# A change to a kernel

A Trainium2 kernel in Tile. Each change is traced through the code before it is run; then its result is given, and at the end why.

## The inputs

From the reference program:

~~~python
D_MODEL = 1024
BATCH = 1
SEQ = 1024
DEPTH = 2
DEC_BATCH = 8
DEC_SEQ = 4
PAST_LEN = 8192
PAGE_SIZE = 128
HEAD_DIM = 64
N_HEADS = D_MODEL // HEAD_DIM
N_GLA = (5 * N_HEADS) // 16
N_RET = (5 * N_HEADS) // 16
N_RWKV = N_HEADS - N_GLA - N_RET
MIX_WIDTH = N_HEADS * HEAD_DIM
RWKV_W = N_RWKV * HEAD_DIM
GLA_DK = HEAD_DIM // 2
GLA_K = N_GLA * GLA_DK
GLA_V = N_GLA * HEAD_DIM
RET_W = N_RET * HEAD_DIM
LORA_W = max(32, int(round(1.8 * D_MODEL ** 0.5 / 32)) * 32)
LORA_A = max(32, int(round(1.8 * D_MODEL ** 0.5 / 32)) * 32)
LORA_G = max(32, int(round(0.6 * D_MODEL ** 0.8 / 32)) * 32)
GLA_LORA = 16
GLA_GATE_NORM = 16.0
CHUNK = 64
D_FF = ((8 * D_MODEL // 3 + 127) // 128) * 128
CONV_W = 3
ALPHA = (2 * DEPTH) ** 0.25
BETA = (8 * DEPTH) ** -0.25
RWKV_GN_EPS = 64e-5
LN_EPS = 1e-5
RMS_EPS = 1e-6
ROPE_BASE = 10000.0
RWKV_SIZES = (RWKV_W, RWKV_W, RWKV_W, LORA_W, LORA_A, LORA_G)
RWKV_COLS = sum(RWKV_SIZES)
GLA_COLS = sum(GLA_SIZES)
~~~

The reference program's inputs, by name, type and shape:

~~~text
x_prompt: float32 [1, 1024, 1024]
x_sample: float32 [8, 4, 1024]
state_rwkv: float32 [2, 8, 6, 64, 64]
state_shift: float32 [2, 8, 1440]
state_gla: float32 [2, 8, 5, 32, 64]
state_ret: float32 [2, 8, 5, 64, 64]
state_conv: float32 [2, 8, 2, 5632]
w_in: float32 [2, 1024, 3696]
rwkv_mu: float32 [2, 1440]
rwkv_w0: float32 [2, 384]
rwkv_bw: float32 [2, 64, 384]
rwkv_a0: float32 [2, 384]
rwkv_ba: float32 [2, 64, 384]
rwkv_bg: float32 [2, 160, 384]
rwkv_kk: float32 [2, 384]
rwkv_ka: float32 [2, 384]
rwkv_rk: float32 [2, 6, 64]
rwkv_lnw: float32 [2, 384]
rwkv_lnb: float32 [2, 384]
gla_bgk: float32 [2, 16, 160]
gla_bgk_b: float32 [2, 160]
gla_norm_w: float32 [2, 64]
w_out: float32 [2, 1024, 1024]
ln1_g: float32 [2, 1024]
ln1_b: float32 [2, 1024]
ln2_g: float32 [2, 1024]
ln2_b: float32 [2, 1024]
ffn_up: float32 [2, 1024, 5632]
ffn_conv_w: float32 [2, 3, 5632]
ffn_conv_b: float32 [2, 5632]
ffn_down: float32 [2, 2816, 1024]
~~~

## The kernel

This version passes the check below. Parts that the changes do not touch are left out, as marked.

~~~python
import math
from contextlib import ExitStack
import numpy as np
import concourse.bass as bass
import concourse.tile as tile
from concourse import mybir
from concourse._compat import with_exitstack
F32 = mybir.dt.float32
F32R = mybir.dt.float32r
I32 = mybir.dt.int32
AF = mybir.ActivationFunctionType
ALU = mybir.AluOpType
PSUM = bass.MemoryType.PSUM
# ... lines 14 to 17 left out
KD = D // P
# ... lines 19 to 37 left out
TT = [(t // 3, (t % 3) * P, P) for t in range(6)] + [(2, NS, P), (2, NS + P, P), (2, 0, NS)]
# ... lines 39 to 56 left out
class Event:
    def set(self, at=0.0):
        self.time = max(Event.clock(), at)
    time = None
class Stream:
    def __init__(self, gen):
        self.gen, self.ready, self.wait = gen, 0.0, None
    def at(self):
# ... lines 65 to 68 left out
        elif w is not None and w():
            self.ready, self.wait = 0.0, None
        return None if self.wait is not None else self.ready
    def step(self, clock):
        x = next(self.gen, self)
        if x is self:
            return False
        if isinstance(x, At):
            self.ready = x
        elif isinstance(x, (int, float)):
            self.ready = clock() + x
        else:
            self.wait = x
        return True
class Model:
    TABLE = {AF.Exp: "e", AF.Tanh: "e", AF.Ln: "l", AF.Gelu_apprx_tanh: "g"}
    def __init__(self):
        self.busy = {e: [(-1.0, 0.0)] for e in ("V", "A", "G", "SP")}
        self.writes, self.reads, self.before, self.floor = {}, {}, {}, {}
        self.bus, self.pe, self.table, self.order = 0.0, 0.0, None, []
    @staticmethod
    def region(ap):
        dims = list(ap.ap)
        size, rows = dims[0]
        if size <= 0:
            size, rows = 1 << 30, 1
        p0, f0 = divmod(ap.offset, size)
        last = sum(s * (n - 1) for s, n in dims[1:])
        return p0, p0 + rows, f0, f0 + last + 1
    @staticmethod
    def dram(ap):
        return 0, 1, ap.offset, ap.offset + sum(s * (n - 1) for s, n in ap.ap) + 1
    def box(self, ap):
        return ap.tensor.name, (self.dram if ap.space == DRAM else self.region)(ap)
# ... lines 103 to 105 left out
    def ready(self, *aps):
        t = 0.0
        for ap in aps:
            n, r = self.box(ap)
            t = max(t, self.latest(self.writes.get(n, {}), r))
        return At(t)
    def idle(self, name):
        return max([self.floor.get(name, 0.0)] + list(self.reads.get(name, {}).values()) + list(self.writes.get(name, {}).values()))
    def deps(self, out, ins):
        t = self.ready(*ins)
        n, r = self.box(out)
        t = max(t, self.floor.get(n, 0.0), self.latest(self.reads.get(n, {}), r), self.latest(self.writes.get(n, {}), r))
        if n in self.before:
            t = max(t, self.idle(self.before[n]))
        return t
    def done(self, out, ins, end, seen):
        for ap in ins:
            n, r = self.box(ap)
            d = self.reads.setdefault(n, {})
            d[r] = max(d.get(r, 0.0), end)
        n, r = self.box(out)
        for d in (self.writes.setdefault(n, {}), self.reads.get(n, {})):
            for q in [q for q in d if r[0] <= q[0] and q[1] <= r[1] and r[2] <= q[2] and q[3] <= r[3]]:
                del d[q]
        self.writes[n][r] = seen
    def place(self, e, at, dur):
        b = self.busy[e]
        i = len(b)
        while i > 1 and b[i - 1][0] >= at:
            i -= 1
        while True:
            t = max(at, b[i - 1][1])
            if i == len(b) or t + dur <= b[i][0]:
                b.insert(i, (t, t + dur))
# ... lines 140 to 143 left out
    def cost(self, e, op, out, ins, func):
        n = int(np.prod(out.shape[1:]))
        m = max([n] + [int(np.prod(i.shape[1:])) for i in ins])
        if e == "V":
            if op == "tensor_tensor_scan":
                o = 2 * m / 960 + 0.05
            elif op in ("tensor_scalar", "tensor_copy"):
                o = m / 1920 + 0.065
            else:
                o = m / 960 + 0.065
            return o, o + 0.15
        if e == "A":
            o = m / 1200 + 0.055
            return o, o + 0.15
        if op == "memset":
            return 0.04, 0.15
        if op == "tensor_copy":
            return m / 960 + 0.12, m / 960 + 0.2
        o = m * 2.34 / 1000 + 0.06
        return o, o + 0.1
    def add(self, e, op, ins_, out, ins, func):
        at = self.deps(out, ins)
        if op == "dma_start":
            kb = int(np.prod(out.shape)) * 4 / 1024
            q = "SP" if e == "SP" else e
            t = self.place(q, at, 0.4 if q == "SP" else 0.06)
            self.bus = max(self.bus, t) + kb / 190
            end = max(t + 1.9, self.bus) + 0.3
            self.done(out, ins, end, end)
        else:
            o, seen = self.cost(e, op, out, ins, func)
            t = self.place(e, at, o)
            if func in self.TABLE and self.TABLE[func] != self.table:
                self.table = self.TABLE[func]
                seen += 1.28
            self.done(out, ins, t + seen, t + seen)
        self.order.append((e, t, ins_))
        return t
    def matmul(self, out, lhsT, rhs, at, dur):
        t = max(at, self.deps_pe(out, (lhsT, rhs)))
        self.done(out, (lhsT, rhs), t + dur + 0.05, t + dur + 0.25)
        return t
    def deps_pe(self, out, ins):
        t = self.ready(*ins)
        n, r = self.box(out)
        t = max(t, self.floor.get(n, 0.0), self.latest(self.reads.get(n, {}), r))
        if n in self.before:
            t = max(t, self.idle(self.before[n]))
        return t
class Timed:
    def __init__(self, model, engine, name):
        self.model, self.engine, self.name = model, engine, name
    def __getattr__(self, op):
        call = getattr(self.engine, op)
        def traced(*args, **kw):
            ins = call(*args, **kw)
            aps = [a for a in list(args) + list(kw.values()) if isinstance(a, bass.AP)]
            func = next((a for a in args if isinstance(a, AF)), None)
            self.model.add(self.name, op, ins, aps[0], aps[1:], func)
            return ins
        return traced
class Pool:
    def __init__(self, model, pool, bufs, since):
        self.model, self.pool, self.bufs, self.since, self.tags = model, pool, bufs, since, {}
    def tile(self, shape, dtype, tag=None, name=None, bufs=None, **kw):
        key = tag or name
        if tag is not None:
            kw["tag"] = tag
        if bufs is not None:
            kw["bufs"] = bufs
        t = self.pool.tile(shape, dtype, name=name, **kw)
        n = t.tensor.name
        h = self.tags.setdefault(key, [])
        b = bufs or self.bufs
        if len(h) >= b:
            self.model.before[n] = h[-b]
        elif self.since:
            self.model.floor[n] = self.since
        h.append(n)
        return t
    def slot(self, tag, bufs=None, ahead=1):
        h, b = self.tags.get(tag, []), bufs or self.bufs
        return At(max([self.model.idle(n) for n in h[len(h) - b:len(h) - b + ahead] if len(h) >= b] or [self.since]))
def late(*times):
    return At(max(times))
class Tensor:
    def __init__(self, tc, engine, model):
        self.tc, self.engine, self.model, self.t, self.last, self.posts = tc, engine, model, 0.0, None, []
        Event.clock = self.clock
    def clock(self):
        return self.t
    def order(self, ins, out, lhsT, rhs, dur):
        ins = ins.ins
        if self.last is not None:
            self.tc.add_manual_dep(ins, self.last.name, mybir.DependencyInfo(mybir.DependencyClass.NoSync, mybir.DependencyReason.DATA),
                                   reason="order of the tensor engine")
        self.last = ins
        self.t = self.model.matmul(out, lhsT, rhs, self.t, dur) + dur
    def after(self, ins, prev):
        if prev is not None:
            self.tc.add_manual_dep(ins.ins, prev.ins.name, mybir.DependencyInfo(mybir.DependencyClass.NoSync, mybir.DependencyReason.DATA),
                                   reason="order of the engine")
        return ins
    def matmul(self, out, lhsT, rhs, start, stop):
        cols = int(np.prod(rhs.shape[1:]))
        dur = 2 * max(0.03, cols * 2 / 2400 + 0.006) if rhs.dtype == F32 else cols / 2400 + 0.0135
        self.order(self.engine.matmul(out, lhsT, rhs, start=start, stop=stop), out, lhsT, rhs, dur)
    def transpose(self, out, in_, identity):
        self.order(self.engine.transpose(out, in_, identity), out, in_, identity, 0.11)
    def post(self, at, do):
        self.posts.append((max(self.t, at) if isinstance(at, At) else self.t + at, len(self.posts), do))
    def flush(self, until):
        for p in sorted(p for p in self.posts if p[0] <= until):
            self.posts.remove(p)
            p[2]()
    def run(self, streams, filler):
        streams = list(streams)
        while streams:
            self.flush(self.t)
            ready = [s for s in streams + filler if s.at() is not None and s.ready <= self.t + 0.02]
            if not ready:
                t = [s.ready for s in streams + filler if s.at() is not None] + [p[0] for p in self.posts]
                self.t = max(self.t, min(t)) + 0.001
                continue
            s = ready[0]
            if not s.step(self.clock):
                (streams if s in streams else filler).remove(s)
@with_exitstack
def step_kernel(ctx: ExitStack, tc: tile.TileContext, xT, wA, wB, wO, wU, wD, pp, pb, lora, bg, bgk, shT, cvT, srw, sgl, srt,
                cst, rot, yT, o_rwp, o_shp, o_glp, o_rtp, o_cvp, o_rws, o_gls, o_rts, depth=DEPTH):
    nc = tc.nc
    M = Model()
    V, A, G, SP = (Timed(M, e, n) for e, n in ((nc.vector, "V"), (nc.scalar, "A"), (nc.gpsimd, "G"), (nc.sync, "SP")))
    TE = Tensor(tc, nc.tensor, M)
    run, ready = TE.run, M.ready
    def pool(name, bufs=1, space=None, stack=ctx, side=None):
        kw = {} if space is None else {"space": space}
        if side is not None:
            kw["side"] = side
        return Pool(M, stack.enter_context(tc.tile_pool(name=name, bufs=bufs, reuse_waits="tile", **kw)), bufs, TE.t)
    cp = pool("cp")
    xp = pool("xp")
    wp = pool("wp")
    dp = pool("dp", 1, DRAM)
    pg = pool("pg", 3, PSUM)
    cs = cp.tile([P, NCS], F32, name="cs")
    def C(name, rows=P, r0=0):
        o, w = CS[name]
        return cs[r0:r0 + rows, o:o + w]
    ident = C("id")
    def eps(i, rows=P):
        o = CS["eps"][0] + i
        return cs[:rows, o:o + 1]
    def split(dst_h, dst_l, src, le=None):
        return A.copy(dst_h, src), (le or G).tensor_tensor(dst_l, src, dst_h.bitcast(F32), ALU.subtract)
    def weight(ap, k, c, per, name, pl=None, bufs=WBUFS):
        out = []
        for a in range(0, k, per):
            n = per * c
            raw = wp.tile([P, 640], F32, tag="wr", name=f"{name}r{a}", bufs=RAW)[:, :n]
            lo = (pl or wp).tile([P, 512 if pl else 640], F32R, tag="wl", name=f"{name}l{a}", bufs=bufs)[:, :n]
            h = (pl or wp).tile([P, 512 if pl else 640], F32R, tag="wh", name=f"{name}h{a}", bufs=bufs)[:, :n]
            SP.dma_start(raw.rearrange("p (a b) -> p a b", a=per), ap[:, a:a + per])
# ... lines 307 to 309 left out
    class Feed:
        def __init__(self, pieces, name):
            self.pieces, self.name, self.raw, self.parts, self.freed, self.ends = pieces, name, [], [], 0, {}
        def load(self, upto):
            while len(self.raw) < min(upto, len(self.pieces)):
                ap = self.pieces[len(self.raw)]
                _, a, b = ap.shape
                raw = wp.tile([P, 640], F32, tag="wr", name=f"{self.name}r{len(self.raw)}", bufs=RAW)[:, :a * b]
                SP.dma_start(raw.rearrange("p (a b) -> p a b", a=a), ap)
                self.raw.append(raw)
        def fill(self):
            while len(self.parts) < min(len(self.pieces), self.freed + WBUFS):
                i = len(self.parts)
                self.load(i + 1)
                _, a, b = self.pieces[i].shape
                lo = wp.tile([P, 640], F32R, tag="wl", name=f"{self.name}l{i}", bufs=WBUFS)[:, :a * b]
                h = wp.tile([P, 640], F32R, tag="wh", name=f"{self.name}h{i}", bufs=WBUFS)[:, :a * b]
                le = "V" if i >= len(self.pieces) - 32 and i % 2 else "G"
                self.ends["A"], self.ends[le] = split(h, lo, self.raw[i], V if le == "V" else G)
                self.parts.append([(h[:, k * b:(k + 1) * b], lo[:, k * b:(k + 1) * b]) for k in range(a)])
# ... lines 330 to 333 left out
        def at(self, first, k):
# ... lines 335 to 339 left out
    def rsqrt(pl, x, mul, add):
        r, n = x.shape
        v, y, t = (pl.tile([P, 12], F32, tag=f"nw{i}", name=f"nw{i}", bufs=2)[:r, :n] for i in range(3))
        V.tensor_scalar(v, x, mul, add, ALU.mult, ALU.add)
        V.tensor_scalar(t.bitcast(I32), v.bitcast(I32), 1, None, ALU.logical_shift_right)
        V.tensor_scalar(y.bitcast(I32), t.bitcast(I32), -1.0, float(0x5f3759df), ALU.mult, ALU.add)
        for _ in range(3):
            V.tensor_tensor(t, y, y, ALU.mult)
            V.scalar_tensor_tensor(t, t, -0.5, v, ALU.mult, ALU.mult)
            V.scalar_tensor_tensor(y, t, 1.5, y, ALU.add, ALU.mult)
        return y
    def mm3(ps, lh, ll, rh, rl, first, last):
        TE.matmul(ps, lh, rh, start=first, stop=False)
        TE.matmul(ps, lh, rl, start=False, stop=False)
        TE.matmul(ps, ll, rh, start=False, stop=last)
# ... lines 355 to 358 left out
    def gemm_ch(w, xs, n, name):
        ps = pg.tile([P, 512], F32, tag="g", name=name)[:, :NB[n][1]]
        xh, xl, _ = xs[n]
# ... lines 362 to 364 left out
    def gemm_steps(feed, first, xs, n, name, free):
        yield late(pg.slot("g"), feed.at(first, 0), ready(xs[n][0][:, 0], xs[n][1][:, 0]))
        ps = pg.tile([P, 512], F32, tag="g", name=name)[:, :NB[n][1]]
        xh, xl, _ = xs[n]
        for k in range(KD):
            if k:
                yield late(feed.at(first, k), ready(xh[:, k], xl[:, k]))
# ... lines 372 to 382 left out
    def x_block(n, pl, feed=None):
        o, w = NB[n]
        hl = xtiles("x", n)
        xs.append(hl)
        raws = []
        for k in range(0, KD, 2):
            raw = pl.tile([P, 2, 384], F32, tag="ra" if k < 6 else "bk", name="x0t", bufs=3 if k < 6 else BK)[:, :, :w]
            for a, b in ((k, k + 1), (k + 1, k + 2)) if n == k == 0 else ((k, k + 2),):
                SP.dma_start(raw[:, a - k:b - k], xT[a:b, :, o:o + w].rearrange("k p t -> p k t"))
                raws.append((a, b, raw[:, a - k:b - k]))
# ... lines 393 to 400 left out
    for l in range(depth):
        last = l == depth - 1
        lstk = ExitStack()
        lp = pool(f"lp{l}", 1, stack=lstk)
# ... lines 405 to 409 left out
        rq = pool(f"rq{l}", 1, stack=rstk)
        rp = pool(f"rp{l}", stack=rstk) if l == 0 else None
        pz = pool(f"pz{l}", 1, PSUM, stack=rstk)
        pm = pool(f"pm{l}", 2, PSUM, stack=rstk)
        MS = [2, 0, 1] + [3 + 3 * j + i for j in range(NPAIR) for i in (1, 0, 2)]
        feed = Feed([wA[l, m][:, a:a + 4] for _ in NB for m in MS for a in (0, 4)] +
                    [wB[l, gi][:, a:a + 2] for gi in range(7) for a in (0, 2, 4, 6)] +
                    [wO[l, m][:, a:a + 4] for _ in NB for m in range(KD) for a in (0, 4)], "wi")
        q = A if l else SP
# ... lines 419 to 435 left out
        if l == 0:
            SP.dma_start(cs, cst)
# ... lines 438 to 441 left out
        V.tensor_scalar(dv[:, 0:12], ppt[:, PP_MU:PP_MU + 12], -1.0, 1.0, ALU.mult, ALU.add)
        V.tensor_scalar(dv[:, 12:18], ppt[:, PP_W0:PP_W0 + 6], 0.5, None, ALU.mult)
        V.tensor_scalar(dv[:, 18:21], ppt[:, PP_KA:PP_KA + 3], 0.5, None, ALU.mult)
        V.tensor_scalar(dv[:, 21:24], ppt[:, PP_KA:PP_KA + 3], -0.5, 1.0, ALU.mult, ALU.add)
# ... lines 446 to 448 left out
        def shifted(ps, n, m, dst, rows=P):
            W = NB[n][1]
# ... lines 451 to 468 left out
            V.scalar_tensor_tensor(dst, ps[:rows], dvc(m, rows), t, ALU.mult, ALU.add)
        def log_gates(n, gk):
            yield ready(gk[32:48])
            z = rq.tile([P, 480], F32, tag="rn", name="z").rearrange("p (i c) -> p i c", i=3)
            tts = [t for t in range(9) if TT[t][0] == n]
            zp = pg.tile([P, 512], F32, tag="g", name="zp")
            for i, tt in enumerate(tts):
                _, o, rows = TT[tt]
                zt = zp[:rows, i * 160:(i + 1) * 160]
                TE.matmul(zt, gk[32:48, o:o + rows], bgkt[32:48], start=True, stop=True)
            for i, tt in enumerate(tts):
                rows = TT[tt][2]
                V.tensor_tensor(z[:rows, i], zp[:rows, i * 160:(i + 1) * 160], pbt[:rows, PB_BGK:PB_BGK + 160], ALU.add)
            es = [wp.tile([P, GW], F32, tag="ev", name="e", bufs=2).rearrange("p (i c) -> p i c", i=2) for _ in range(2)]
# ... lines 483 to 486 left out
            for r, a, b, e in rg:
                A.activation(e[:r], e[:r], AF.Ln, bias=eps(3, r))
                V.scalar_tensor_tensor(z[:r, a:b], z[:r, a:b], 0.0, e[:r], ALU.min, ALU.subtract)
                SP.dma_start(tokd[tts[a]:tts[b - 1] + 1, :r, 640:800].rearrange("i p c -> p i c"), z[:r, a:b])
        def removal_key(n, j, k):
            o, W = NB[n]
            rn = rq.tile([P, 480], F32, tag="rn", name="rn")[:, :W]
# ... lines 494 to 501 left out
            TE.post(ready(rn), lambda: (SP.dma_start(rkvd[:, 2, j, o:o + W], rn), stored(n)))
        PLACE = (0, 1, 3)
        shifted_in = [Event() for _ in NB]
# ... lines 505 to 516 left out
        def group_a(n):
            o, W = NB[n]
            later, due = [], At(0)
            for q, m in enumerate(MS):
                j, i = divmod(m - 3, 3)
                ps = yield from gemm_steps(feed, 2 * (n * NA + q), xs, n, f"pa{m}_{n}", True)
                key = m == 2 or m > 3 and i == 1
                if key:
                    yield from rest_of(later, due)
                    later, due = [], At(0)
                t = rq.tile([P, 384], F32, tag="kn" if key else "mx", name="mx", bufs=1 if key else 2)[:, :W]
                if m < 3:
# ... lines 529 to 532 left out
                    else:
                        A.activation(t[:rows], t[:rows], AF.Tanh, scale=0.5)
                        V.tensor_scalar(t[:rows], t[:rows], 0.5, 0.5, ALU.mult, ALU.add)
                    TE.post(ready(t[:rows]), lambda m=m, t=t[:rows]: (SP.dma_start(shd[m, :t.shape[0], o:o + W], t), stored(n)))
                    if m == 2:
                        A.copy(t[32:48], ps[32:48])
                else:
                    shifted(ps, n, m, t)
                    TE.post(ready(t), lambda p=PLACE[i], j=j, t=t: (SP.dma_start(rkvd[:, p, j, o:o + W], t), stored(n)))
# ... lines 542 to 547 left out
                if key:
                    later.append(log_gates(n, t) if m == 2 else removal_key(n, j, t))
# ... lines 550 to 552 left out
        def pq(name):
            return pz.tile([P, 512], F32, tag="q", name=name)
        class Batch:
            pass
        def rwkv_front(s):
# ... lines 558 to 562 left out
            s.sh = [rp.tile([P, 2, P], F32, tag="sh", name="sh", bufs=3)[:, :, :W], rp.tile([32, P], F32, tag="sg", name="sg", bufs=3)[:, :W]]
            SP.dma_start(s.sh[0], shd[0:2, :, cols].rearrange("i p t -> p i t"))
            SP.dma_start(s.sh[1], shd[2, :32, cols])
            x = rp.tile([P, 3, NPAIR, P], F32, tag="x", name="x", bufs=XB)[:, :, :, :W]
            SP.dma_start(x.rearrange("p i j t -> p (i j) t"), rkvd[:, 0:3].rearrange("p i j t -> p (i j) t")[:, :, cols])
            r, k, kkn = (x[:, i] for i in range(3))
            s.v = tmp("v", bufs=2)[:, :, :W]
            SP.dma_start(s.v, rkvd[:, 3, :, cols])
            s.ra, s.bk = tmp("ra", 256, 3), tmp("bk", 256, BK)
            s.p = rp.tile([P, 390], F32, tag="pt", name="pt", bufs=3)[:, 0:NPAIR * s.g * (s.t + 1)].rearrange("p (j c t) -> p j c t", j=NPAIR, c=s.g)
# ... lines 573 to 582 left out
            yield late(ready(s.sh[0]), pm.slot("m", ahead=2))
            zw, za = (pmt(n)[:, 0:NPAIR * W].rearrange("p (j t) -> p j t", j=NPAIR) for n in ("zw", "za"))
            for i, z in enumerate((zw, za)):
                for j in range(NPAIR):
                    hs = slice(i * 64, i * 64 + 64)
                    TE.matmul(z[:, j], lorat[hs, j * P:(j + 1) * P], s.sh[0][hs, 0], start=True, stop=True)
# ... lines 589 to 593 left out
            V.tensor_scalar(L, L, -0.5 * EXPM05, -0.5 * EXPM05, ALU.mult, ALU.add)
            mask = C("scan")[:, 0:NS] if s.smp else C("scan")[:, NS:NS + P]
            for j in range(NPAIR):
                V.tensor_tensor_scan(L[:, j], mask, L[:, j], 0.0, ALU.mult, ALU.add)
# ... lines 598 to 606 left out
            V.scalar_tensor_tensor(ta, ta, 1.0, kkn, ALU.add, ALU.mult)
# ... lines 608 to 613 left out
        def rwkv_gram(s):
            W = s.W
# ... lines 616 to 625 left out
            else:
                g5 = s.gm.rearrange("p j (c h t) -> p j c h t", c=2, h=2)
                for j0, j1 in ((0, 2), (2, 3)):
                    for h in range(2):
# ... lines 630 to 635 left out
                        yield pm.slot("m")
            yield from rwkv_solve(s)
        def rwkv_tok(s):
# ... lines 639 to 642 left out
            yield late(ready(s.v), pm.slot("m"))
# ... lines 644 to 652 left out
            yield pm.slot("m")
            if s.smp:
# ... lines 655 to 658 left out
                yield late(ready(s.rk), pm.slot("m"))
            else:
                for j0, j1 in ((0, 2), (2, 3)):
# ... lines 662 to 666 left out
                    yield late(ready(s.rk), pm.slot("m"))
# ... lines 668 to 671 left out
        def rwkv_solve(s):
# ... lines 673 to 684 left out
            def solve():
                for g, x in pieces(gd):
                    SP.dma_start(x, g)
                TE.post(ready(gd), rows)
            def rows():
                N = rq.tile([P, 1024], F32, tag="S", name="N")[:4 * ns]
                SP.dma_start(N, gd.unsqueeze(1).to_broadcast([ns, 4, 1024]))
                N = N.rearrange("p (s t) -> p s t", t=32)
                U = rp.tile([P, 8, 32], F32, tag="U", name="U")[:4 * ns]
                G.tensor_copy(U.rearrange("p s t -> p (s t)"), C("unit", 4 * ns))
                for i in range(31):
# ... lines 696 to 699 left out
                    V.tensor_tensor(U[:, 0:nr, i + 1:32], U[:, 0:nr, i + 1:32], tm, ALU.add)
                TE.post(ready(U), lambda: back(U))
            def back(U):
                for g in range(4):
                    SP.dma_start(ud.rearrange("q (r g t) -> q g r t", g=4, t=32)[:, g], U[g:4 * ns:4])
                TE.post(ready(ud), join)
            def join():
                for g, x in pieces(ud):
                    SP.dma_start(g, x)
# ... lines 709 to 711 left out
        def rwkv_merge(s):
# ... lines 713 to 719 left out
                TE.matmul(ps[0:32, i * 32:(i + 1) * 32], g[0:32, 64:96], ident[0:32, 0:32], start=True, stop=True)
            A.copy(x11[0:32], ps[0:32, :384])
            yield ready(x11[0:32])
            ps = pq("tps")
            for i, g in enumerate(gs):
                TE.matmul(ps[32:64, i * 32:(i + 1) * 32], g[0:32, 96:P], x11[0:32, i * 32:(i + 1) * 32], start=True, stop=True)
            A.copy(x11[32:64], ps[32:64, :384])
            yield ready(x11[32:64])
            ps = pq("ups")
            for i, g in enumerate(gs):
                TE.matmul(ps[0:32, i * 32:(i + 1) * 32], x11[32:64, i * 32:(i + 1) * 32], g[32:64, 96:P], start=True, stop=True)
            A.copy(s.gm[0:32].rearrange("p j (c t) -> p j c t", t=P)[:, :, :, 96:P],
                   ps[0:32, :384].rearrange("p (j c t) -> p j c t", j=NPAIR, c=4))
            yield ready(s.sh[0], s.sh[1])
            rwkv_gate(s)
        def rwkv_gate(s):
            gp = pq("gp")
            TE.matmul(gp[:s.W, 0:384], s.sh[0][:, 1], bgt[:, 0], start=True, stop=False)
            TE.matmul(gp[:s.W, 0:384], s.sh[1], bgt[0:32, 1], start=False, stop=True)
            s.gc = rp.tile([P, 384], F32, tag="gc", name="gc")[:s.W]
            A.copy(s.gc, gp[:s.W, 0:384])
        def rwkv_core(Cn, gmc, savc, state, update, ysd):
            C2, w = 2 * Cn, len(gmc) * P
            zy = pz.tile([P, 512], F32, tag="zy", name="zy")
            hd = [(g[:, h], slice(j * P + h * 64, j * P + h * 64 + 64)) for j, g in enumerate(gmc) for h in range(2)]
            yield from state(zy)
            for i, (g, c) in enumerate(hd):
# ... lines 747 to 750 left out
            sp = pz.tile([P, 512], F32, tag="su", name="sp")
# ... lines 752 to 759 left out
        def prompt_chunk(s, c, st, new, ysd):
# ... lines 761 to 767 left out
            def update():
                up = pz.tile([P, 512], F32, tag="su", name="up")
# ... lines 770 to 774 left out
                for j in range(NPAIR):
                    for h in range(2):
                        hs = slice(h * 64, h * 64 + 64)
                        V.scalar_tensor_tensor(new[hs, j, hs], up[hs, j * 64:(j + 1) * 64], s.p[hs, j, c, 64:65], new[hs, j, hs], ALU.mult, ALU.add)
            gmc = [s.gm[:, j, c * 256:(c + 1) * 256].rearrange("p (h t) -> p h t", h=2) for j in range(NPAIR)]
            yield from rwkv_core(64, gmc, savc, state, update, ysd)
        def sample_chunk(s, ysd):
            ss = rp.tile([P, NPAIR, 512], F32, tag="gm", name="ss", bufs=GB)
            for j in range(NPAIR):
                SP.dma_start(ss[:, j].rearrange("p (b v) -> p b v", b=8), srw[l, j])
# ... lines 785 to 800 left out
            for j in range(NPAIR):
                sx = (rp if j == 1 else rq).tile([P, 1152 if j == 1 else 1024], F32, tag="x" if j == 1 else "S", name="sx", bufs=XB if j == 1 else 1)[:64, :1024]
                up = pz.tile([P, 512], F32, tag="q" if j == 1 else "su", name="ups")
# ... lines 804 to 810 left out
                V.tensor_tensor(ss[:, j], ss[:, j], up, ALU.add)
                s3 = ss[:, j].rearrange("p (b v) -> p b v", b=8)
                V.tensor_tensor(s3, s3, s.p[:, j, :, 4:5].to_broadcast([P, 8, 64]), ALU.mult)
                TE.post(ready(s3), lambda j=j, s3=s3: SP.dma_start(o_rws[l, j], s3))
        def rwkv_out(s):
# ... lines 816 to 828 left out
            G.tensor_tensor(bv, bv, pbt[:rows, PB_LNB:PB_LNB + 384], ALU.add)
# ... lines 830 to 832 left out
            G.tensor_tensor(y, y, bv, ALU.add)
            V.tensor_tensor(y, y, s.gc, ALU.mult)
            TE.post(ready(y), lambda: SP.dma_start(ydram[s.b, :rows, 0:384], y))
        bt = []
        for b in (0, 1, 2, 3, 4, 5, 6, 7, TS):
            s = Batch()
            s.b, s.smp = b, b == TS
            s.fronted, s.grams, s.solved, s.tok, s.chained, s.done = (Event() for _ in range(6))
            bt.append(s)
# ... lines 842 to 865 left out
        def chains():
            for s in bt:
# ... lines 868 to 871 left out
                yield late(ready(s.gm, s.sav), 0.0 if s.smp else ready(sts[state_at[0]]), pz.slot("zy"))
                if s.smp:
                    yield from sample_chunk(s, s.ys[:NS])
                else:
                    for c in range(2):
                        if c:
                            yield late(ready(sts[state_at[0]]), pz.slot("zy"))
# ... lines 879 to 884 left out
            for j in range(NPAIR):
                for h in range(2):
                    hs = slice(h * 64, h * 64 + 64)
                    SP.dma_start(o_rwp[l, j, hs], sts[state_at[0]][hs, j, hs])
        grp = [[Event() for _ in range(9)] for _ in range(7)]
        def group_b():
            for gi in range(7):
                for tt, (n, o, rows) in enumerate(TT):
                    yield late(pg.slot("g"), feed.at(2 * 3 * NA + 4 * gi, 0))
                    ps = pg.tile([P, 512], F32, tag="g", name="gt")
                    xh, xl, both = xs[n]
                    for k in range(KD):
                        if k:
                            yield feed.at(2 * 3 * NA + 4 * gi, k)
# ... lines 899 to 907 left out
                    if tt == TS:
                        pl, ph, ps = ps[0:NS, 0:GW], ps[NS:2 * NS, 0:GW], wp.tile([P, GW], F32, tag="ev", name="ev", bufs=2)[:NS] if gi in (2, 6) else t
                        A.copy(ps, ph)
                        V.tensor_tensor(ps, ps, pl, ALU.add)
# ... lines 912 to 915 left out
                    elif gi in (2, 6):
                        A.activation(t, ps, AF.Tanh, scale=0.5)
                        V.scalar_tensor_tensor(t, t, 1.0, ps, ALU.add, ALU.mult)
                    else:
                        A.copy(t, ps)
                    def store(gi=gi, tt=tt, rows=rows, t=t):
                        o_ = gi * GW + (160 if gi > 1 else 0)
                        SP.dma_start(tokd[tt, :rows, o_:o_ + GW], t)
# ... lines 924 to 926 left out
        def groups():
            yield from group_a(1)
            yield from group_a(2)
            SP.dma_start(o_shp[l], nsh)
# ... lines 931 to 947 left out
        if l:
            jstk.close()
            rp = pool(f"rp{l}", stack=rstk)
        run([Stream(chains()), Stream(grams()), Stream(toks()), Stream(fronts())], filler)
        TE.flush(1e9)
        rstk.close()
        gstk = ExitStack()
        gp_ = pool(f"gp{l}", 1, stack=gstk)
        pn = pool(f"pn{l}", 1, PSUM, stack=gstk)
# ... lines 957 to 960 left out
        class LayerNorm:
            def __init__(self, n, acc, pl, ps, bufs, sq):
                W = NB[n][1]
                self.n, self.acc, self.ps, self.sqs = n, acc, ps, sq
                self.s1 = pl.tile([P, 384], F32, tag="s1", name="s1", bufs=bufs)[:, :W]
                self.s2 = pl.tile([P, 384], F32, tag="s2", name="s2", bufs=bufs)[:, :W]
            def add(self, k, eng=None):
                acc = self.acc
                if k == 0:
                    self.ends = {"A": A.activation(self.s2, acc[0], AF.Square)}
                    return
                sq = self.sqs[0].tile([P, 386 if self.sqs[1] == "u" else 384], F32, tag=self.sqs[1], name="sq", bufs=self.sqs[2])[:, :NB[self.n][1]]
                self.ends["A"] = A.activation(sq, acc[k], AF.Square)
                self.ends["V"] = V.tensor_tensor(self.s1, acc[0] if k == 1 else self.s1, acc[k], ALU.add)
                ins = (eng or G).tensor_tensor(self.s2, self.s2, sq, ALU.add)
                if eng is V:
                    self.ends["V"] = ins
            def stats(self):
                s1, s2 = self.s1, self.s2
                W = NB[self.n][1]
# ... lines 981 to 1028 left out
        def gla_front(s, tt):
# ... lines 1030 to 1066 left out
            s.at = at = gp_.tile([P, 5, P], F32, tag="at", name="at", bufs=3)[:rows, :, :w]
# ... lines 1068 to 1074 left out
        def gla_back(s, tt, dst):
            rows, smp, qT, at, v, qk, eb = s.rows, s.smp, s.qT, s.at, s.v, s.qk, s.eb
# ... lines 1077 to 1132 left out
        def ret_front(s, tt):
# ... lines 1134 to 1165 left out
            s.at = at = gp_.tile([P, 5, P], F32, tag="at", name="rat", bufs=3)[:rows, :, :rows]
# ... lines 1167 to 1175 left out
        def ret_back(s, tt, dst):
            rows, smp, qT, at, v, qk = s.rows, s.smp, s.qT, s.at, s.v, s.qk
# ... lines 1178 to 1182 left out
            if not smp:
                for h in range(5):
                    hs, _, g = hx(h)
# ... lines 1186 to 1188 left out
            if smp:
# ... lines 1190 to 1193 left out
                for h in range(5):
                    _, iq, g = hx(h)
# ... lines 1196 to 1229 left out
        held = [0]
        def room():
            return held[0] < 3
        def loads(which):
            c, w = ((0, 800), (1120, 960))[which]
            for i, tt in enumerate(ORDER):
# ... lines 1236 to 1242 left out
                SP.dma_start(s.tk, tokd[tt, :rows, c:c + w])
                if which:
# ... lines 1245 to 1247 left out
                    SP.dma_start(s.rt, rot[tt, :rows])
                    s.tk = s.tk.rearrange("p (i c) -> p i c", i=3)
                s.loaded.set(late(ready(s.tk), ready(s.rt)) if which else ready(s.tk))
# ... lines 1251 to 1254 left out
                SP.dma_start(s.gt, tokd[tt, :rows, c + w:c + w + GW])
        def fronts(which):
            for i, tt in enumerate(ORDER):
# ... lines 1258 to 1262 left out
                s.front.set(ready(s.at))
        def gla_backs():
            for i, tt in enumerate(ORDER):
# ... lines 1266 to 1272 left out
                def store(s=s, tt=tt, y=y):
                    SP.dma_start(ydram[tt, :TT[tt][2], 384:704], y)
                    s.out.set(ready(ydram[tt, :TT[tt][2], 384:704]))
                TE.post(ready(y), store)
                yield pn.slot("b", BB, 3)
        ys = [None] * 3
        yready = [Event() for _ in range(3)]
        def ret_backs():
            for i, tt in enumerate(ORDER):
# ... lines 1282 to 1286 left out
                SP.dma_start(s.yt[:, 0:704], ydram[tt, :TT[tt][2]])
# ... lines 1288 to 1291 left out
                yield pn.slot("b", BB)
        def yrows():
            for i, tt in enumerate(ORDER):
# ... lines 1295 to 1300 left out
                for g in range(2):
# ... lines 1302 to 1307 left out
                    yield pg.slot("g")
# ... lines 1309 to 1312 left out
        def out_proj(n):
            yield yready[n]
            o, W = NB[n]
            acc = [gp_.tile([P, 384], F32, tag="ac", name="ac", bufs=8)[:, :W] for _ in range(KD)]
            ln = LayerNorm(n, acc, gp_, lambda name: pg.tile([P, 512], F32, tag="g", name=name), 2, (gp_, "sq", 1))
            for m in range(KD):
# ... lines 1319 to 1322 left out
                V.scalar_tensor_tensor(acc[m], xr, ALPHA, ps, ALU.mult, ALU.add)
                ln.add(m, V if n == 2 else G)
            yield late(ready(ln.s1, ln.s2), pg.slot("g", ahead=2))
# ... lines 1326 to 1335 left out
        ln1, ln1_at = [None] * 2, [Event() for _ in range(2)]
# ... lines 1337 to 1342 left out
        SP.dma_start(o_glp[l, 0:P], sg[:, 0])
        SP.dma_start(o_glp[l, P:160], sg[:32, 1])
        for g in range(3):
# ... lines 1346 to 1348 left out
            for h0 in range(0, g_, 64):
                SP.dma_start(o_rtp[l, g * P + h0:g * P + h0 + 64], sr[h0:h0 + 64, g, h0:h0 + 64])
        gstk.close()
        fstk, jstk = ExitStack(), ExitStack()
        jp = pool(f"jp{l}", 1, stack=jstk, side="right")
        fp = pool(f"fp{l}", 1, stack=fstk)
        pd = pool(f"pd{l}", 5, PSUM, stack=fstk)
        acc = [[(jp if n else fp).tile([P, w], F32, tag=f"acc{n}", name=f"acc{n}", bufs=8) for _ in range(KD)] for n, (o, w) in enumerate(NB)]
# ... lines 1357 to 1361 left out
        def up_conv(t, i, n, w, prev):
            W = NB[n][1]
# ... lines 1364 to 1367 left out
            elif n == 1:
                G.tensor_copy(u[:, 0:2], prev[:, 384:386])
# ... lines 1370 to 1372 left out
            else:
                s = u[:, 0:48].rearrange("p (b t) -> p b t", b=8)
                G.tensor_copy(s[:, :, 0:2], cvt[:, t].rearrange("p (b t) -> p b t", b=8))
                G.tensor_copy(u[:, 48:50], prev[:, 384:386])
# ... lines 1377 to 1383 left out
            for uu, ln_, c0, three in rg:
                for tap in (1, 0):
# ... lines 1386 to 1391 left out
                    V.scalar_tensor_tensor(cv, src, pc(PP_CV + 4 * t + tap), cv, ALU.mult, ALU.add)
# ... lines 1393 to 1400 left out
        def up(j, ahead=None):
            hs, cs = [], []
            for i in range(2):
                t = j + i * NJ
                w, prev = weight(wU[l, t], KD, P, 4, f"wU{t}"), None
                for n in range(3):
                    c, prev = up_conv(t, i, n, w, prev)
                    cs.append(c)
                    if i:
                        hs.append(up_gate((cs[n], c), n))
            return hs
        def up_blocks(j, between):
            w = [weight(wU[l, j + i * NJ], KD, P, 4, f"wU{j + i * NJ}") for i in range(2)]
            prev, hs = [None] * 2, []
            for n in range(3):
# ... lines 1416 to 1418 left out
                for i in range(2):
                    c, prev[i] = up_conv(j + i * NJ, i, n, w[i], prev[i])
                    cs.append(c)
                hs.append(up_gate(cs, n))
# ... lines 1423 to 1425 left out
        def down(m, n, group, hs, ws):
            ps = pd.tile([P, 512], F32, tag="d", name="pd")[:, :NB[n][1]]
            for i, (h, w) in enumerate(zip(hs, ws)):
                mm3(ps, w[m][0], w[m][1], h[n][0], h[n][1], i == 0, i == len(hs) - 1)
            if group:
                V.tensor_tensor(acc[n][m], acc[n][m], ps, ALU.add)
            if group < 2:
                V.scalar_tensor_tensor(acc[n][m], x1[n][group][:, m].bitcast(F32), ALPHA, acc[n][m] if group else ps, ALU.mult, ALU.add)
# ... lines 1434 to 1437 left out
        for j in range(0, NJ - 2, 2):
            hs, ws = [], []
            for i in range(2):
                hs.append(up(j + i) if j + i else up_blocks(0, lambda hs: None))
                ws.append(wd(j + i))
# ... lines 1443 to 1445 left out
        def last_downs(n, hs):
            for m in range(KD):
                with tc.high_priority(offset=3000):
                    down(m, n, NJ, [hs_, hs], ws)
                    lns[n].add(m, V if n == 2 else G)
        def normed(n, lns, acc, xs, gb2, out):
# ... lines 1452 to 1454 left out
            for k in range(KD):
                SP.dma_start(out[k, :, o:o + W], acc[n][k])
        def normed_rest(lns, *args):
            for n in (1, 2):
                yield late(ready(lns[n].s1, lns[n].s2), pg.slot("g", ahead=2))
# ... lines 1460 to 1462 left out
                yield from normed(n, lns, *args)
        args = (lns, acc, xs, gb2, yT if last else xdram)
        hs_, ws = up(NJ - 2), [wd(NJ - 2), wd(NJ - 1)]
        hs = up_blocks(NJ - 1, lambda hs: last_downs(0, hs))
        SP.dma_start(o_cvp[l], ncv)
        last_downs(1, hs)
        lns[0].stats()
        last_downs(2, hs)
        if last:
            lns[1].stats()
            list(normed(0, *args))
            list(normed(1, *args))
            lns[2].stats()
            list(normed(2, *args))
            jstk.close()
        else:
            list(normed(0, *args))
            normed_later = normed_rest(*args)
        fstk.close()
        lstk.close()
_A_COLS = []
for _m in range(NA):
    if _m == 0:
        _A_COLS += list(range(1152, 1280))
    elif _m == 1:
        _A_COLS += list(range(1280, 1408))
    elif _m == 2:
        _A_COLS += list(range(1408, 1440)) + list(range(2400, 2416)) + [-1] * 80
    else:
        _j, _i = divmod(_m - 3, 3)
        _A_COLS += list(range(_i * 384 + _j * P, _i * 384 + (_j + 1) * P))
_A_COLS = np.array(_A_COLS)
_GL, _RT = 1440, 2416
# ... lines 1496 to 1549 left out
    slots = [(0, h) for h in range(4)] + [(1, h) for h in range(4)] + [(0, 4), (1, 4)]
# ... lines 1551 to 1564 left out
def host_inputs(inp):
    f = {k: np.asarray(v) for k, v in inp.items()}
    L = DEPTH
# ... lines 1568 to 1580 left out
    par.append(cv.reshape(L, 8 * NJ, P))
# ... lines 1582 to 1596 left out
def host_outputs(o):
    L = DEPTH
    y = np.empty((T, D), np.float32)
    y[_TOK] = o["yT"].reshape(D, T).T
    sh = np.empty((L, 9, 1440), np.float32)
    c = np.where(_A_COLS < 1440, _A_COLS, -1)
    sh[..., c[c >= 0]] = o["o_shp"].transpose(0, 3, 2, 1).reshape(L, 9, NA * P)[..., c >= 0]
# ... lines 1604 to 1610 left out
    out = (y[:SEQ].reshape(1, SEQ, D), y[SEQ:].reshape(NSEQ, NSTEP, D), rwp, sh[:, :1], glp, rtp, cv[:, :1], rws, sh[:, 1:], gls, rts, cv[:, 1:])
    return tuple(np.ascontiguousarray(a) for a in out)
def kernel(**inputs):
# ... lines 1614 to 1616 left out
    arrays, args = {}, {}
    for name, a in host_inputs(inputs).items():
        arrays[f"in_{name}_dram"] = a
        args[name] = nc.dram_tensor(f"in_{name}_dram", a.shape, mybir.dt.from_np(a.dtype), kind="ExternalInput").ap()
    for name, shape in OUTS.items():
        args[name] = nc.dram_tensor(f"out_{name}_dram", shape, F32, kind="ExternalOutput").ap()
    with tile.TileContext(nc, schedule_with_timeline_sim=True) as tc:
        step_kernel(tc, **args)
    r = _run(nc, [arrays], core_ids=[0])
    return host_outputs({name: r.results[0][f"out_{name}_dram"] for name in OUTS})
~~~

## The check

Each version is built for the chip and then run in the instruction-level simulator with its race detector on. The run must end, and the outputs must be finite and agree with the reference within bounds. A version can fail by a data race, a semaphore race, a deadlock, NaN or inf, wrong values, a read of memory that it has not written, or a refusal by the build. The simulator fills memory that was never written with NaN and refuses most reads of bytes that still belong to an earlier tile. Tile gives a tile its slot at its first write; tiles of one tag take their slots in the order in which the code first writes them, while other ready work may be reordered; a deadlock over slots is found when the kernel is built. The race detector takes semaphore waits and drains, with what follows from them, as order. Queue order serves between TensorE's matmuls and transposes, except in the row-tile case below; on another engine it does not order a compute instruction's write after an earlier compute instruction's read, whatever the distance. It also counts as data races, when nothing orders them, two engines on one PSUM bank and 32-partition quadrant, reads included; two matmuls from different row tiles of one tiling mode into one bank and quadrant; and two Pool instructions in which different Q7 cores both read or both write the same 16 partitions, the cores being counted from each operand's start partition. A wait on an engine's compute instruction covers its earlier compute instructions. Most reads of SBUF or PSUM bytes last written under another tensor's name are refused, padding included.

## Change 1, to the kernel above

~~~diff
--- before.py
+++ after.py
@@ -1480,6 +1480,9 @@
             normed_later = normed_rest(*args)
         fstk.close()
         lstk.close()
+    for e in ("SP",):
+        for (_, _, prev), (_, _, ins) in zip(*(lambda o: (o, o[1:]))(sorted((x for x in M.order if x[0] == e), key=lambda x: x[1]))):
+            TE.after(ins, prev)
 _A_COLS = []
 for _m in range(NA):
     if _m == 0:
~~~

### Trace

1. The one hunk, after the layer loop in `step_kernel`:
   - `for e in ("SP",):` selects the sync-queue records of `M.order`.
   - `sorted(..., key=lambda x: x[1])` puts them in order of the modelled start `t`.
   - `zip(*(lambda o: (o, o[1:]))(...))` pairs neighbours, and `TE.after(ins, prev)` adds a NoSync edge making `ins` follow `prev`.
   - No buffer, bank, semaphore, shape or index changes. The touched thing is the issue order of every SP DMA in both layers.

2. Is the expression well formed? `o` is a list of triples `(e, t, ins_)`, as `self.order.append((e, t, ins_))` writes them. For n records, zip gives pairs (0,1), (1,2), up to (n-2,n-1). `TE.after` uses `ins.ins` and `prev.ins.name`; `order` uses `ins.ins` on the same kind of engine result, and `traced` passes on what `call` returned. The sort key is only `t` and the sort is stable. This closes without a fault.

3. Can the edges remove a needed wait? A NoSync edge only adds order; the data waits Tile makes are unchanged. No new access, tile or operand appears. Races, wrong values and unwritten reads therefore have no new source. What remains is whether the edges contradict orders that already hold.

4. Does `M.order` stand in code order? As appended it does, but sorted by `t` it need not. `place` looks back with `while i > 1 and b[i - 1][0] >= at: i -= 1` and inserts into an earlier gap if `t + dur <= b[i][0]`. An SP DMA traced later, with an early `at`, gets a smaller `t` than one traced before it. The chain then makes a code-earlier DMA follow a code-later one. The tensor engine's own chain in `order` never does this, since it links to `self.last`. Backward edges are harmless only if the model knows every dependency that leads from the code-earlier DMA to the later one.

5. First suspicion: slots of one tag. Tiles of tag "wr" are first written in code order, so raw i+1 cannot get its slot ahead of raw i. The model bounds raw i only by `self.before[n] = h[-b]`, that is, by `idle` of raw i-RAW. Nothing carries raw i's time over to raw i+1.

6. Are those idle times monotone? In `Feed.fill`, `le = "V" if i >= len(self.pieces) - 32 and i % 2 else "G"`. `wO` gives 3·8·2 = 48 pieces, so the last 32 are all from wO, at 4·128 = 512 columns. A subtract costs 512·2.34/1000 + 0.06 = 1.26 µs on G, with reading over at 1.36, and 512/960 + 0.065 = 0.60 µs on V, over at 0.75. If an even piece p and odd p+1 become ready together, with G and V both free, p is idle at +1.36 and p+1 at +0.75. A G backlog widens this; a V backlog narrows it.

7. Follow that pair: raw p+RAW gets `at` = T+1.36 and raw p+1+RAW gets T+0.75. With SP free in the model, the second is placed first. The new chain makes raw p+RAW wait for raw p+1+RAW, directly or through neighbours. Slot order makes raw p+1+RAW wait for raw p+RAW. That is a cycle over slots. RAW and lines 330 to 333 are left out, so the exact trip is not countable.

8. Second suspicion: reuse across pools. A new pool's first tiles carry only `self.floor[n] = self.since`, with since = `TE.t`. Before `rstk.close()`, `TE.flush(1e9)` issues posts whose ready time lies beyond `TE.t`, such as `SP.dma_start(ydram[s.b, :rows, 0:384], y)`; `flush` does not advance `TE.t`. That store's t is above `TE.t`.

9. Then `gp_` opens at the same `TE.t`, and `SP.dma_start(s.tk, tokd[tt, :rows, c:c + w])` may be placed before that store if tokd is ready. If the tile lies on bytes the store reads, it must wait for the store's release, while the chain puts the store behind it. The addresses are not printed, so overlap is probable, not shown. At `gstk.close()`, o_glp and o_rtp stores precede the new pools.

10. Weighing: nothing can race or change values; the danger is a total SP order built from an approximate clock that lacks tag order and old-pool releases. With hundreds of SP DMAs in two layers, one inversion suffices. The forecast is a cycle found when the kernel is built, most likely over slots.

Verdict before the run: it deadlocks (chance of passing: 12 in 100).

### Result

The version deadlocked.

~~~text
DeadlockException: Deadlock detected!
Tile pt_3157 (needed by I-3315, InstMemset from kernel.py::199) is waiting for a slot of tag 'pt' (without tag= or offset=, a tile's tag is its name) of pool 'rp0' (bufs=3); all of that tag's slots are held by pt_1311, pt_1753, pt_2465.
Tile rn_2415 (needed by I-2416, InstActivation from kernel.py::199) is waiting for a slot of tag 'rn' (without tag= or offset=, a tile's tag is its name) of pool 'rq0' (bufs=1); all of that tag's slots are held by rn_2073.
Tile U_3176 (needed by I-3177, InstTensorCopy from kernel.py::199) is waiting for a slot of tag 'U' (without tag= or offset=, a tile's tag is its name) of pool 'rp0' (bufs=1); all of that tag's slots are held by U_2580.
Tile wih70_2538 (needed by I-2539, InstTensorCopy from kernel.py::199) is waiting for a slot of tag 'wh' of pool 'wp' (bufs=4); all of that tag's slots are held by wih66_2383, wih67_2401, wih68_2483, wih69_2501.
Tile wir74_2541 (needed by I-2542, InstDMACopy from kernel.py::199) is waiting for a slot of tag 'wr' of pool 'wp' (bufs=4); all of that tag's slots are held by wir70_2386, wir71_2404, wir72_2486, wir73_2504.
If the tiles on a line above must be live at the same time, raise bufs= for their tag or give some of them another tag.
  line 1626, in kernel: with tile.TileContext(nc, schedule_with_timeline_sim=True) as tc:
~~~

## Trying a fix

Step 4 found it: backward edges in the sorted chain. The message shows blocked tags pt, rn, U, wh and wr; wir74_2541 waits on wir70 to wir73, though piece 74 precedes step 6's last 32 of 148. It prints no edge. Predecessors must be traced earlier.

~~~diff
--- before.py
+++ after.py
@@ -1482,6 +1482,8 @@
         lstk.close()
     for e in ("SP",):
-        for (_, _, prev), (_, _, ins) in zip(*(lambda o: (o, o[1:]))(sorted((x for x in M.order if x[0] == e), key=lambda x: x[1]))):
-            TE.after(ins, prev)
+        o = [x for x in M.order if x[0] == e]
+        for i, (_, t, ins) in enumerate(o):
+            prev = max((x for x in o[:i] if x[1] <= t), key=lambda x: x[1], default=None)
+            TE.after(ins, prev[2] if prev else None)
 _A_COLS = []
 for _m in range(NA):
~~~

Each SP DMA now follows the nearest modelled predecessor among those traced before it, so every new edge agrees with code order, as do slot order and the waits on older tiles. No cycle can close through them as long as the last use of an old tile is traced before the write that takes its slot. Modelled inversions are left free rather than forced. A changed issue order could still expose a hidden fault in a left-out part or in semaphore use, but no data wait is removed; passing is likely. Chance of passing: 88 in 100.

The patched version passed the check.

The run confirms that the neighbour pairing in modelled order was the fault and that edges following the trace order build and pass; the patched version was not run on a chip. It shows neither which pair closed the cycle nor whether a posted store took part. The patch cures the fault and keeps an SP chain. It gives up the pairs whose modelled and traced orders disagree, and even some that agree: each DMA gets at most one predecessor.

## Why change 1 failed

Tile fixes the first writes within a tag, and a slot's release comes after the last use of its tile. An order edge must agree with both; a NoSync edge is as hard as a wait when instructions are being ordered. The rule on first writes comes from the check's text.

Before the change no loop chained the SP queue. Tile could issue any DMA whose data and slot were ready, so an inverted modelled start in `place` put no order edge on the SP queue. The trace order, by contrast, is the order of the first writes in each tag. Edges that only point forward in it add no cycle as long as the last use of an old tile is traced before the write that takes its slot. Left-out lines keep that from being read off everywhere, but the patched version did build.

On a chip. The build stops while the instructions are being ordered, so no program exists and nothing reaches a chip.

The trace in hindsight. The forecast was right, and steps 4 and 10 decided it: an SP order from an approximate clock, turned into hard edges. The passing run bears this out, since the patched version keeps the modelled starts and makes no edge against the trace order. Step 10 says too much with "one inversion suffices": an inversion closes a cycle only where a slot order, a release or another dependency runs the other way.

Step 6 counts only the subtracts and leaves out `A.copy(dst_h, src)`, whose result each subtract reads. The two copies run in turn on A, 0.48 µs each and seen 0.15 later. If both raws land together, p is idle at +1.99 and p+1 at +1.86: the idle times stay inverted, but by 0.13 µs and not 0.61. An SP DMA takes 0.4 µs in `place`, so raw p+1+RAW does not fit before raw p+RAW, and step 7's "the second is placed first" is false for this example. A G backlog could still widen the gap enough. The example of steps 6 and 7 is also not the reported place, because `le` is "G" for the pieces that the message names. Step 7 rested on left-out RAW, which the message gives as 4.

Step 9's cycle across pools stays open; the tiles named are all in `rp0`, `rq0` and `wp`.

To carry over. When a change turns a cost model's start times into hard order edges on one queue, check that the sorted order keeps every tag's first-write order and slot release; a model that fills gaps or omits tag order can close a cycle.
